# A change to a kernel

A Trainium2 kernel in raw Bass. Each change is traced through the code before it is run; then its result is given, and at the end why.

## The inputs

From the reference program:

~~~python
D_MODEL = 1024
BATCH = 1
SEQ = 1024
DEPTH = 1
DEC_BATCH = 8
DEC_SEQ = 8
PAST_LEN = 4096
PAGE_SIZE = 128
HEAD_DIM = 64
MIX_WIDTH = D_MODEL
RWKV_WIDTH = MIX_WIDTH // 2
ATTN_WIDTH = MIX_WIDTH - RWKV_WIDTH
RWKV_HEADS = RWKV_WIDTH // HEAD_DIM
ATTN_HEADS = ATTN_WIDTH // HEAD_DIM
DECAY_LORA = 32
AAA_LORA = 32
GATE_LORA = 96
RWKV_PROJ = 3 * RWKV_WIDTH + DECAY_LORA + AAA_LORA + GATE_LORA
IN_PROJ = RWKV_PROJ + 3 * ATTN_WIDTH
DILATED = ((128, 1), (512, 4), (2048, 16))
WIN_MAX = 2048
ROPE_THETA = 10000.0
N_GROUPS = 4
EXPERTS_PER_GROUP = 8
N_EXPERTS = N_GROUPS * EXPERTS_PER_GROUP
TOP_K_INNER = 2
EXPERT_FF = 256
PLE_DIM = 256
RMS_EPS = 1e-6
LNX_EPS = 1e-5 * HEAD_DIM
NEG_INF = -1e30
kernel_name = 'hymba_rwkv7_dilated_hmoe_step'
~~~

The reference program's inputs, by name, type and shape:

~~~text
x_prompt: float32 [1, 1024, 1024]
x_sample: float32 [8, 8, 1024]
cache_k_win: float32 [1, 8, 2048, 8, 64]
cache_v_win: float32 [1, 8, 2048, 8, 64]
state_wkv: float32 [1, 8, 8, 64, 64]
state_shift: float32 [1, 8, 1696]
p_prompt: float32 [1, 1, 1024, 256]
p_sample: float32 [1, 8, 8, 256]
norm_mix: float32 [1, 1024]
w_in: float32 [1, 1024, 3232]
mu_shift: float32 [1, 1696]
decay_w0: float32 [1, 512]
decay_w2: float32 [1, 32, 512]
iclr_a0: float32 [1, 512]
iclr_a2: float32 [1, 32, 512]
gate_g2: float32 [1, 96, 512]
k_k: float32 [1, 512]
k_a: float32 [1, 512]
r_k: float32 [1, 8, 64]
lnx_w: float32 [1, 512]
lnx_b: float32 [1, 512]
attn_out_norm: float32 [1, 512]
w_out: float32 [1, 1024, 1024]
norm_ffn: float32 [1, 1024]
router_group_w: float32 [1, 1024, 4]
router_group_b: float32 [1, 4]
router_expert_w: float32 [1, 1024, 32]
router_expert_b: float32 [1, 32]
expert_w_gate: float32 [1, 32, 1024, 256]
expert_w_up: float32 [1, 32, 1024, 256]
expert_w_down: float32 [1, 32, 256, 1024]
norm_ple: float32 [1, 1024]
ple_gate_w: float32 [1, 1024, 1024]
ple_proj: float32 [1, 256, 1024]
norm_final: float32 [1024]
~~~

## The kernel

This version passes the check below. Parts that the changes do not touch are left out, as marked.

~~~python
import numpy as np
import concourse.bass as bass
from concourse import mybir
from contextlib import ExitStack
D = 1024
KD = D // 128
S = 1024
NB, NT = 8, 8
TS = NB * NT
T = S + TS
CW = 64
NC = S // CW
NCH = NC + 1
H, E = 8, 64
RW = H * E
J = H // 2
LORA = 160
RP = 3 * RW + LORA
IP = RP + 3 * RW
TT = 9
CHUNKS = [(0, 352), (352, 352), (704, 384)]
# ... lines 22 to 52 left out
def raw_out(act, bank, n, raw, rows=128):
# ... lines 54 to 60 left out
def inputs(nc, g):
    with ExitStack() as ctx:
        sb = lambda n, s: ctx.enter_context(nc.sbuf_tensor(n, s, f32))
        sem = g.sems["inputs"].__getitem__
        bank = g.bank
# ... lines 66 to 70 left out
        edge, ends = g.edges[:, 3 * J:3 * J + 2, :], g.ends[:, 3 * J:3 * J + 2, :]
        rows = (128, 32)
        x_in = [sem(f"x{i}") for i in range(6)]
        squared, summed, meaned, rooted, normed, w_in, done, evac, tail, tail_evac, first, mixed, mixed_b, params = (
            sem(n) for n in NAMES["inputs"][6:])
        with nc.Block() as block:
# ... lines 77 to 100 left out
            def _(act):
                def squares(n, ks):
# ... lines 103 to 218 left out
def rwkv(nc, g):
    with ExitStack() as ctx:
        sb = lambda n, s: ctx.enter_context(nc.sbuf_tensor(n, s, f32))
# ... lines 222 to 238 left out
        st, w0t = sb("st", [128, 2, E]), sb("w0t", [128, E])
# ... lines 240 to 243 left out
        bank = g.bank
# ... lines 245 to 250 left out
        sn = flat(wt[:, :, :])[:, 0:NB * E].rearrange("p (b e) -> p b e", b=NB)
        yT, cen, squares = kk, flat(xb[:, :, :]), tmp
# ... lines 253 to 262 left out
        PER = {"z": 10, "x": 10, "t": 8}
# ... lines 264 to 266 left out
        turned_piece = lambda n: (SUBS[n][0], min(SUBS[n][1], NC - SUBS[n][0]))
# ... lines 268 to 275 left out
        at = {z: x for x, z in enumerate(SLOTS)}
        hs = lambda hh: slice(64 * hh, 64 * hh + 64)
        qs = lambda hh, c: hs(hh if c % 2 == 0 else 1 - hh)
# ... lines 279 to 284 stand in the diff
        def jobs(j):
# ... lines 286 to 304 left out
        s = g.sems["rwkv"] | g.sems["early"]
# ... lines 306 to 311 left out
        with nc.Block() as block:
            @block.sync
            def _(sp):
# ... lines 315 to 329 left out
                load_wg(0)
# ... lines 331 to 348 stand in the diff
                        next_w3("r", jn)
# ... lines 350 to 352 left out
                    if jn == J - 1:
                        for q in "rkv":
                            sp.wait_ge(s[q + "_mm"], 3 * J)
# ... lines 356 to 365 stand in the diff
            @block.tensor
            def _(pe):
# ... lines 368 to 372 left out
                def spread(of, out, part):
                    for tt in range(4 * part, min(4 * part + 4, TT)):
                        n = rows_of(tt)
                        for h in range(2):
                            mm = pe.matmul(out[E * h:E * h + E, 128 * (tt % 4):128 * (tt % 4) + n],
# ... lines 378 to 385 left out
                def job(j, q, n, rows=range(KD)):
# ... lines 387 to 391 left out
                    if rows[0] == 0 and i >= 3:
                        qb, nb, pb = todo[i - 3]
                        if pb is None:
                            pe.wait_ge(s["t_ev"], nb + 1)
                        else:
                            pe.wait_ge(s[qb + "_ev"], 3 * pb + nb + 1)
                    elif rows[0] == 0 and j == J:
                        pe.wait_ge(s["t_ev"], 6)
# ... lines 400 to 410 left out
                def attention_part(h):
# ... lines 412 to 416 left out
                    if h == 0:
                        pe.wait_ge(g.qkv_in, 16)
                        pe.wait_ge(s["b_xev"], PER["x"] * J)
                        pe.wait_ge(s["b_tev"], PER["t"] * J)
                    if kd == 0 and at_ >= 3:
                        qb, nb, pb = todo[at_ - 3]
                        if pb is None:
                            pe.wait_ge(s["t_ev"], 3 * (qb == "h") + nb + 1)
# ... lines 425 to 427 left out
                    if kd == KD - 1:
                        mm.then_inc(s["t_mm"], 1)
                def slot(j, x):
# ... lines 431 to 470 left out
                    elif z[0] == "bonus":
                        a, w = CHUNKS[z[1]]
                        pe.wait_ge(s["a_rkr"], j + 1)
                        mm = pe.matmul(out[:, 0:w], g.headones[:, :], tmp[:, a:a + w], start=True, stop=True)
                    elif z[0] == "gm":
                        pe.wait_ge(s["a_bk"], j + 1)
# ... lines 477 to 485 left out
                    elif z[0] == "v":
                        pe.wait_ge(s["a_v"], j + 1)
# ... lines 488 to 515 left out
                def between(j):
                    jn, jp = after(j), before(j)
                    ahead, behind = jn is not None, jp is not None
# ... lines 519 to 526 left out
                    if 0 <= j < J:
                        pe.wait_ge(s["b_xev"], PER["x"] * (j + 1))
                        pe.wait_ge(s["b_tev"], PER["t"] * (j + 1))
                        pe.wait_ge(s["v_ev"], 3 * j + 3)
                    if ahead and j <= 0:
# ... lines 532 to 534 left out
                    for n in range(3):
                        if ahead and n:
# ... lines 537 to 555 stand in the diff
                        for part in range(3):
                            spread(stat, bank[NORM_SPREAD[part]], part).then_inc(s["d_bc"], 1)
                    for n in range(6):
                        if ahead:
                            job(j, "r", n // 2, halves[n % 2])
                        if behind and n == 1:
# ... lines 562 to 564 left out
                        if ahead and n == 1:
                            pe.wait_ge(s["a_sq"], jn + 1)
                            if behind:
                                pe.wait_ge(s["d_bcx"], 3 * jp + 1)
                            head_sums(tmp, bank[7]).then_inc(s["a_ss"], 1)
                        if ahead and n == 3:
                            pe.wait_ge(s["a_rec"], jn + 1)
                            if behind:
                                pe.wait_ge(s["d_bcx"], 3 * jp + 3)
                            for part in range(3):
                                spread(kstat, bank[KEY_SPREAD[part]], part).then_inc(s["a_nb"], 1)
# ... lines 576 to 580 left out
                def products_am(j):
                    pe.wait_ge(s["a_k"], j + 1)
# ... lines 583 to 595 left out
                def inverse_part(j, h):
# ... lines 597 to 600 left out
                    elif kind == "z":
                        pe.wait_ge(s["b_tev"], PER["t"] * j + 2 * (lv - 1) + sub + 1)
                    elif kind == "x":
                        if lv == 0:
                            pe.wait_ge(s["b_initx"], 2 * j + sub + 1)
                        pe.wait_ge(s["b_zev"], PER["z"] * j + 2 * lv + sub + 1)
                    else:
                        pe.wait_ge(s["b_xev"], PER["x"] * j + 2 * lv + sub + 1)
# ... lines 609 to 624 left out
                def step_u(j, c):
# ... lines 626 to 628 left out
                    if c < NC:
                        pe.wait_ge(s["c_sev"], (NC + 1) * j + c + 1)
# ... lines 631 to 635 left out
                    mm.then_inc(s["c_u"], 1)
# ... lines 637 to 639 left out
                    if c == 8:
                        pe.wait_ge(s["c_yev"], 2 * j + 1)
                    if c == NC:
                        pe.wait_ge(s["c_sev"], (NC + 1) * (j + 1))
                    for hh in range(2):
                        if c < NC:
                            pe.matmul(yout(c, hh), st[hs(hh), c % 2, :], query[hs(hh), c, :], start=True, stop=False)
                        else:
                            pe.matmul(yout(c, hh), g.ident[hs(hh), hs(hh)], w0s[hs(hh), 1, :, :], start=True, stop=False)
                def step_state(j, c):
                    pe.wait_ge(s["c_uev"], NCH * j + c + 1)
                    pe.wait_ge(s["c_uev1"], NCH * j + c + 1)
                    if c < NC:
                        for hh in range(2):
                            mm = pe.matmul(bank[2][hs(hh), SC], bkt[:, c, hh, :], uv[:, c, hh, :], start=False, stop=True)
                        mm.then_inc(s["c_s"], 1)
# ... lines 656 to 661 stand in the diff
                    def parts(n):
                        for h in todo[:n]:
# ... lines 664 to 675 left out
                    pe.wait_ge(s["a_query"], jp + 1)
# ... lines 677 to 679 left out
                    for c in range(NCH):
                        step_u(jp, c)
                        parts(1)
                        if j < J - 1 and c == 14:
                            pe.wait_ge(s["b_xev"], PER["x"] * (j + 1))
                            pe.wait_ge(s["b_tev"], PER["t"] * (j + 1))
# ... lines 686 to 698 left out
                        if j == J and c < 7:
                            attention_part(3 * KD + 2 * c + 1)
# ... lines 701 to 706 stand in the diff
                        mm = pe.matmul(bank[3][hs(hh), :], bkt[:, NC, hh, :], uvm[:, hh, :, :], start=True, stop=True)
                    mm.then_inc(s["c_s"], 1)
                pe.wait_ge(s["ready"], 1)
# ... lines 710 to 714 left out
            def _(act):
                def shift_out(j, q, n, b):
                    a, w = CHUNKS[n]
# ... lines 718 to 726 left out
                def attention_out(m):
                    i, n = m // 3, m % 3
                    a, w = CHUNKS[n]
                    act.wait_ge(s["t_mm"], m + 1)
                    act.activation((g.qr, g.kr)[i][:, a:a + w], bank[job_bank(J - 1, "qh"[i], n)][:, 0:w], ACT.Copy).then_inc(s["t_ev"], 1)
                def between(j):
                    jn, jp = after(j), before(j)
                    ahead, behind, own = jn is not None, jp is not None, 0 <= j < J
# ... lines 735 to 742 left out
                    def side(z):
# ... lines 744 to 746 left out
                        if z[0] == "start":
                            end = act.activation(w0s[:, :, :, :].rearrange("p a b t -> p b a t"),
                                                 b[:, 0:128].rearrange("p (b a t) -> p b a t", b=NB, a=2), ACT.Copy)
                        elif z[0] == "turn":
                            end = act.activation(w0t[:, :], b[:, 0:E], ACT.Copy)
                        elif z[0] in ("bk", "v"):
                            c0, c1 = 4 * z[1], min(4 * z[1] + 4, NCH)
                            if z[0] == "bk":
                                end = act.activation(bkt[:, c0:c1, :, :].rearrange("p c h e -> p (c h e)"), b[:, 0:128 * (c1 - c0)], ACT.Copy)
                            else:
                                for i in range(min(2, c1 - c0)):
                                    to = uv[64:128, c0 + i:c1:2, :, :].rearrange("p c h e -> p c (h e)")
                                    end = act.activation(to, b[64 * i:64 * i + 64, 0:128 * to.shape[1]].rearrange("p (c x) -> p c x", x=128), ACT.Copy)
# ... lines 760 to 766 stand in the diff
                        act.wait_ge(s["a_ar1"], j + 1)
                        act.activation(query[:, :, :], ar[:, :, 1, :], ACT.Copy).then_inc(s["a_query"], 1)
                    if ahead:
# ... lines 770 to 772 left out
                    if ahead and jn:
                        act.wait_ge(s["a_v"], jn)
                        act.wait_ge(s["a_rkr"], jn)
                        out("k", 0)
                    if ahead:
# ... lines 778 to 781 left out
                    if j == J - 1:
                        act.wait_ge(s["a_rkr"], J)
# ... lines 784 to 794 stand in the diff
                    if ahead and not jn:
# ... lines 796 to 798 left out
                    if ahead:
                        act.wait_ge(s["a_cum"], jn + 1)
                        act.activation(gain_before[:, :], cumb[:, :], ACT.Exp, scale=-LOGC)
                        out("k", 1)
                    if behind:
                        act.wait_ge(s["d_eps"], jp + 1)
                        act.activation(stat[:, :], stat[:, :], ACT.Sqrt).then_inc(s["d_root"], 1)
# ... lines 806 to 808 left out
                    if ahead:
# ... lines 810 to 812 left out
                        act.activation(gain[:, :], cum[:, :], ACT.Exp, scale=-LOGC).then_inc(s["a_exp"], 1)
                        act.wait_ge(s["a_kk"], jn + 1)
                        act.activation(tmp[:, :], kk[:, :], ACT.Square).then_inc(s["a_sq"], 1)
# ... lines 816 to 822 left out
                    if ahead:
                        act.wait_ge(s["a_max"], jn + 1)
                        act.activation(kstat[:, :], kstat[:, :], ACT.Sqrt).then_inc(s["a_root"], 1)
# ... lines 826 to 877 left out
            def _(dve):
# ... lines 879 to 890 left out
                        dve.tensor_copy(g.ends[:, J * KIND[q] + j, :], raw[:, S::NT + 1]).then_inc(s["ends"], 1)
# ... lines 892 to 902 left out
                    dve.tensor_tensor(cumb[:, :], cum[:, :], lw[:, :], ALU.subtract).then_inc(s["a_cum"], 1)
# ... lines 904 to 914 left out
                def between(j):
                    jn, jp = after(j), before(j)
                    ahead, behind, own = jn is not None, jp is not None, 0 <= j < J
# ... lines 918 to 960 left out
                        dve.tensor_scalar(stat[0:64, 16:18], bank[3][0:64, 16:18], 1.0 / E, LNX_EPS, ALU.mult, ALU.add).then_inc(s["d_eps"], 1)
# ... lines 962 to 971 left out
                    if behind:
                        for n, (a, w) in enumerate(SPANS):
                            dve.wait_ge(s["d_bc"], 3 * jp + n + 1)
                            dve.scalar_tensor_tensor(out=cen[:, a:a + w], in0=cen[:, a:a + w], scalar=param("lnx_w", jp),
                                                     in1=bank[NORM_SPREAD[n]][:, 0:w], op0=ALU.mult, op1=ALU.mult).then_inc(s["d_bcx"], 1)
# ... lines 977 to 980 left out
                    if behind:
                        dve.drain()
                        for n, (a, w) in enumerate(CHUNKS):
                            dve.wait_ge(s["g_mm"], 3 * jp + n + 1)
                            dve.tensor_tensor(cen[:, a:a + w], cen[:, a:a + w], bank[job_bank(j, "g", n)][:, 0:w], ALU.mult).then_inc(s["g_ev"], 1)
                    if ahead:
                        dve.wait_ge(s["a_ss"], jn + 1)
                        dve.tensor_scalar(kstat[:, 0:16], bank[7][:, 0:16], 1e-24, None, ALU.max)
                        dve.tensor_scalar(kstat[0:64, 16:18], bank[7][0:64, 16:18], 1e-24, None, ALU.max).then_inc(s["a_max"], 1)
# ... lines 990 to 992 left out
                    if ahead:
                        dve.wait_ge(s["a_root"], jn + 1)
                        dve.reciprocal(kstat[:, :], kstat[:, :]).then_inc(s["a_rec"], 1)
                    if own:
                        pairs(3)
                    if ahead:
                        for n, (a, w) in enumerate(SPANS):
                            dve.wait_ge(s["a_nb"], 3 * jn + n + 1)
                            dve.tensor_tensor(kk[:, a:a + w], kk[:, a:a + w], bank[KEY_SPREAD[n]][:, 0:w], ALU.mult).then_inc(s["a_nbx"], 1)
# ... lines 1002 to 1010 left out
                    if ahead:
                        if own:
                            wait_made(dve, j, at[("v", 4)])
                            dve.wait_ge(s["a_query"], j + 1)
                        dve.drain()
                        dve.wait_ge(s["a_exp"], jn + 1)
                        dve.scalar_tensor_tensor(out=ar[:, :, 0, :], in0=c3(kk[:, :]), scalar=-1.0, in1=c3(gain_before[:, :]), op0=ALU.mult, op1=ALU.mult)
                        dve.tensor_tensor(bk[:, :, 0, :], c3(tmp[:, :]), c3(gain_inv[:, :]), ALU.mult).then_inc(s["a_k"], 1)
                        dve.tensor_tensor(bk[:, :, 1, :], c3(k[:, :]), c3(gain_inv[:, :]), ALU.mult).then_inc(s["a_bk"], 1)
# ... lines 1020 to 1022 left out
                        dve.tensor_tensor(ar[:, :, 1, :], c3(r[:, :]), c3(gain[:, :]), ALU.mult).then_inc(s["a_ar1"], 1)
                        dve.scalar_tensor_tensor(out=tmp[:, :], in0=r[:, :], scalar=param("r_k", jn), in1=k[:, :], op0=ALU.mult, op1=ALU.mult).then_inc(s["a_rkr"], 1)
                        shift_in(jn, "v", 0)
                        shift_in(jn, "v", 1)
                def first_parts(j):
                    cs = lambda sub: slice(8 * sub, 8 * sub + 8)
                    x = xa[j % 2]
                    for sub in range(2):
# ... lines 1031 to 1033 left out
                        dve.tensor_tensor(x[:, cs(sub), :], b3(bank[MB[sub]], 8), br(g.m_level[:, 0, :], 8), ALU.mult)
                        dve.tensor_tensor(alow[:, cs(sub), :], b3(bank[EB[sub]], 8), br(g.m_low[:, 0, :], 8), ALU.mult)
# ... lines 1036 to 1042 stand in the diff
                    for sub in range(2):
                        dve.tensor_tensor(xb[:, cs(sub), :], xb[:, cs(sub), :], br(g.m_eye[:, :], 8), ALU.add).then_inc(s["b_initx"], 1)
                def inverse_out(j, h):
                    sub, lv, kind = h % 2, level(h), kind_of(h)
                    ev, od = b3(bank[EB[sub]], 4), b3(bank[OB[sub]], 4)
                    dve.wait_ge(s["b_" + kind], PER[kind] * j + 2 * lv + sub + 1)
# ... lines 1049 to 1060 left out
                def inverse_and_steps(j):
                    jp = before(j)
                    todo = list(range(PARTS)) if j < J else []
                    def parts(n):
                        for h in todo[:n]:
                            inverse_out(j, h)
# ... lines 1067 to 1073 stand in the diff
                        shift_in(j, "v", 2).then_inc(s["a_v"], 1)
                    if jp is None:
                        parts(PARTS)
                        return
                    for c in range(NCH):
                        dve.wait_ge(s["c_u"], NCH * jp + c + 1)
                        dve.tensor_copy(uv[0:64, c, 1, :], bank[1][0:64, 0:E]).then_inc(s["c_uev1"], 1)
                        parts(1)
                        if c < NC:
                            dve.wait_ge(s["c_s"], (NC + 1) * jp + c + 1)
                            dve.tensor_scalar(st[:, (c + 1) % 2, :], bank[2][:, SC], chunk_gain[:, jp % 2, c:c + 1], None, ALU.mult).then_inc(s["c_sev"], 1)
                        parts(1)
                    dve.drain()
                    dve.wait_ge(s["c_uev"], NCH * (jp + 1))
                    dve.wait_ge(s["c_y"], NCH * (jp + 1))
# ... lines 1089 to 1091 left out
                    last.then_inc(s["c_um"], 1)
                    dve.wait_ge(s["c_s"], (NC + 1) * (jp + 1))
                    dve.tensor_tensor(sn[:, :, :], bank[3][:, :].rearrange("p (b e) -> p b e", b=NB), s0[jp % 2][:, :, :], ALU.add)
                    dve.drain()
                    dve.tensor_tensor(sn[:, :, :], sn[:, :, :], seq_gain[:, jp % 2, :].unsqueeze(2).broadcast_to([128, NB, E]), ALU.mult).then_inc(s["d_in"], 1)
# ... lines 1097 to 1101 left out
                dve.memset(raw_r[:, 0:1], 0.0).then_inc(s["ready"], 1)
# ... lines 1103 to 1107 left out
SCALE = E ** -0.5
NSEL = 1280
KB = NSEL // 128
def attention(nc, g):
# ... lines 1112 to 1119 stand in the diff
        qr, kr = g.qr[:, 0:T], g.kr
        vt = sb("vt", [128, TT, 128])
# ... lines 1122 to 1133 left out
        s = g.sems["attention"]
# ... lines 1135 to 1137 left out
        TURNS = [(0, 4), (4, 4), (8, 3)]
# ... lines 1139 to 1152 left out
        for x, z in enumerate(slots):
# ... lines 1154 to 1158 left out
        def wait_slot_read(pe, j, x):
            pe.wait_ge(free[x % 2], uses(x % 2) * j + x // 2 + 1)
# ... lines 1161 to 1168 stand in the diff
                for j in range(J):
                    sp.wait_ge(s["q_done"], 2 * j + 2)
                    sp.dma_start(g.o_kT[128 * j:128 * j + 128, :], kr[:, :]).then_inc(s["q_outs"], 16)
                    sp.wait_ge(s["v_ev"], 3 * j + 3)
                    sp.dma_start(g.o_v[0:S, :].rearrange("(t p) c -> p t c", p=128)[:, :, 128 * j:128 * j + 128], vt[:, 0:8, :]).then_inc(s["q_outs"], 16)
                    sp.dma_start(g.o_v[S:T, 128 * j:128 * j + 128], vt[0:64, 8, :]).then_inc(s["q_outs"], 16)
                    sp.wait_ge(s["d_scored"], j + 1)
                    sp.dma_start(g.cache[:, :], g.d_vcj[j]).then_inc(s["vc_in"], 16)
                    if j + 1 < J:
                        sp.wait_ge(s["v_mm"], 3 * j + 3)
                        sp.dma_start(w3[:, :, :, :], g.d_wqkv[j + 1]).then_inc(s["q_w"], 16)
# ... lines 1180 to 1196 stand in the diff
                pool.drain()
                pool.memset(qd[:, :, :, :], 0.0).then_inc(s["zeroed"], 1)
                g.clear(pool, "feed_forward")
            @block.tensor
            def _(pe):
                def project(j):
                    if j:
                        pe.wait_ge(s["q_w"], 16 * j)
                    else:
                        pe.wait_ge(g.qkv_in, 16)
                    for i in range(2 if j else 0):
                        for n, (a, w) in enumerate(CHUNKS):
                            if i and n:
                                pe.wait_ge(free[n - 1], uses(n - 1) * j)
                            for k in range(KD):
# ... lines 1212 to 1218 stand in the diff
                                if j:
                                    pe.wait_ge(s["q_ev"], 6 * (j - 1) + 3 * n + c + 1)
                                pe.matmul(bank[QK[n][c]][:, 0:w], rot[:, :], (qr, kr)[n][:, a:a + w], start=True, stop=True).then_inc(s["q_rot"], 1)
# ... lines 1222 to 1401 left out
            def _(dve):
# ... lines 1403 to 1463 left out
                def decode_pick(j):
# ... lines 1465 to 1467 left out
                    dve.wait_ge(s["d_valued"], j + 1)
# ... lines 1469 to 1479 stand in the diff
                    for i in range(8):
# ... lines 1481 to 1500 left out
G, EPG, NE, FF = 4, 8, 32, 256
# ... lines 1502 to 1506 left out
NW, NX = 4, 3
# ... lines 1508 to 1510 left out
TURNS = [(e,) for e in range(SINGLES - 4 * len(PAIRED))]
# ... lines 1512 to 1514 left out
IN_TURN = [e for places in TURNS for e in places]
load_of = {e: n for n, e in enumerate(IN_TURN)}
turn_of = lambda e: next(u for u, places in enumerate(TURNS) if e in places)
# ... lines 1518 to 1520 left out
WSIZE = 2 * KD * FF + 2 * D
def rows_of(t):
    return min(128, T - 128 * t)
def split_weights(x):
    gate, up, down = x[:, 0:KD * FF], x[:, KD * FF:2 * KD * FF], x[:, 2 * KD * FF:WSIZE]
# ... lines 1526 to 1539 left out
def feed_forward(nc, g):
    with ExitStack() as ctx:
        sb = lambda n, s, d=f32: ctx.enter_context(nc.sbuf_tensor(n, s, d))
        bank = g.bank
# ... lines 1544 to 1584 left out
        s = g.sems["feed_forward"]
        kept, w_in, wd_in, xg_in = ([s[f"{n}{i}"] for i in range(m)] for n, m in (("kept", 3), ("w", NW), ("wd", NW), ("x", NX)))
        LOADS = ((gain, g.d_ffn_gain), (wr, g.d_wr), (br, g.d_br), (upper, g.d_upper), (iota, g.d_iota),
                 (w4, g.d_w4), (w32, g.d_w32), (fixed, g.d_fixed), (i32t, g.d_i32t), (valid, g.d_valid), (tokv, g.d_tokv), (pad_a, g.d_pad_a))
        with nc.Block() as block:
            @block.sync
            def _(sp):
                for dst, src in LOADS:
                    if dst is i32t:
                        sp.wait_ge(s["summed"], 1)
                    sp.dma_start(dst, src).then_inc(s["consts"], 16)
# ... lines 1596 to 1598 left out
                for t in range(TT):
                    sp.wait_ge(s["xnorm"], t + 1)
                    sp.dma_start(g.xn[128 * t:128 * t + 128, :], xn[:, t % 3, :]).then_inc(kept[t % 3], 16)
# ... lines 1602 to 1608 left out
                for u in range(turn_of(IN_TURN[NE - NW - 1]) + 2):
                    for m in (load_of[e] + NW for e in TURNS[u]):
                        if m < NE:
                            which = sp.value_load(order[0:1, IN_TURN[m]:IN_TURN[m] + 1], min_val=0, max_val=NE - 1)
                            sp.wait_ge(s["up"], u + 1)
                            load_chosen_up(sp, g, weights[m % NW], which, w_in[m % NW])
                    for m in (load_of[e] + NW for e in TURNS[u - 1] if u):
                        if m < NE:
# ... lines 1617 to 1624 stand in the diff
                pool.memset(g.h[64:128, TT - 1, :], 0.0).then_inc(s["zeroed"], 1)
                for i in range(3):
                    pool.wait_ge(kept[i], 16 * len(range(i, TT, 3)))
                pool.wait_ge(s["idx"], 1)
                for u, places in enumerate(TURNS):
                    if u == next(n for n, places in enumerate(TURNS) if max(places) >= NW):
# ... lines 1631 to 1633 left out
                    for i, e in enumerate(places):
# ... lines 1635 to 1638 left out
            def _(pe):
                def project(t):
                    r = rows_of(t)
                    for part, rows in ((0, g.rwT), (1, g.attT)):
# ... lines 1643 to 1651 left out
                        for i in range(2):
                            if t:
                                pe.wait_ge(s["evicted"], 4 * (t - 1) + 2 * part + i + 1)
                            for k in range(J):
# ... lines 1656 to 1662 stand in the diff
                                mm = pe.matmul(bank[2 * part + i][:, :], rows[:, k, 128 * t:128 * t + 128], wo[:, J * part + k, 512 * i:512 * i + 512],
                                               start=(k == 0), stop=(k == J - 1))
# ... lines 1665 to 1714 left out
                def up(u):
# ... lines 1716 to 1739 left out
                def down(u):
# ... lines 1741 to 2056 left out
def later_passes(nc, g):
    with ExitStack() as ctx:
        sb = lambda n, s, d=f32: ctx.enter_context(nc.sbuf_tensor(n, s, d))
        bank = g.bank
# ... lines 2061 to 2183 left out
def finish(nc, g):
    with ExitStack() as ctx:
        sb = lambda n, s: ctx.enter_context(nc.sbuf_tensor(n, s, f32))
        sem = g.sems["finish"].__getitem__
        bank = g.bank
# ... lines 2189 to 2318 left out
CACHE_POSITIONS = [x for x in range(1536) if x % 16 < 8] + list(range(1536, 2048))
def masks():
# ... lines 2321 to 2336 left out
    rot = np.zeros((128, 128))
# ... lines 2338 to 2342 left out
    count = log_count(np.arange(128)[:, None] + (S - 128) - np.arange(S)[None, :])
    r = np.arange(128)
    mcache = log_count(2048 + (r % NT)[:, None] - np.array(CACHE_POSITIONS)[None, :])
    token = NT * (r // 16) + r % NT
    own = np.arange(TS)[None, :]
    mnew = np.where(token[:, None] // NT == own // NT, log_count(token[:, None] % NT - own % NT), -8e30)
# ... lines 2349 to 2356 left out
    return dict(routing, mcache=f(mcache), mnew=f(mnew), own_tok=f(token[:, None] == own), own_half=f(own_half), cos=f(np.cos(ang)), sin=f(np.sin(ang)), rot=f(rot), count=f(count), m_low=f(low), m_level=f(level), m_pair=f(pair), m_seq=f(mseq), m_eye=f(two(s == t)),
                keep=f(np.broadcast_to(keep, (128, T))), ones=f(np.ones((128, 128))), headones=f(p // E == q // E), ident=f(p == q),
                center=f((p == q) - (p // E == q // E) / E), headsel=f(p // E == np.arange(2)[None, :]))
def lay_out(i):
# ... lines 2361 to 2383 left out
    return dict(masks(), kcj=kcj, wqkv=wqkv, wrkv=wrkv, x=x, wout=c(a["w_out"][0]), ffn_gain=over(a["norm_ffn"][0]), final_gain=over(a["norm_final"]),
# ... lines 2385 to 2388 left out
                edges=c(edges), stT=c(a["state_wkv"][0].transpose(1, 3, 0, 2).reshape(RW, NB * E)))
OUTS = dict(ends=(128, 3 * J + 2, 1 + NB), pwkv=(RW, E), swkv=(RW, NB * E), kT=(RW, T), v=(T, RW), y=(T, D))
NAMES = dict(
# ... lines 2392 to 2402 stand in the diff
    feed_forward="summed meaned rooted gained projected evicted added zeroed squared f_meaned f_rooted consts xnorm turned evac logits lev "
                 "p_in shifted exped counted ranked placed found idx ordered p_done p_out "
                 "x_turned xev up silu gated h_turned h down yev stored0 stored1 kept0 kept1 kept2 w0 w1 w2 w3 wd0 wd1 wd2 wd3 x0 x1 x2",
    later_passes="tok_in zero_in scat idx_in x_in turned xev up silu h down yev stored w0 w1 rows combined y0 y1",
    finish="gain_in combined squared meaned rooted normed turned evac gates sigd updated y_squared y_meaned y_rooted y_ready outs y0 y1 y2 y3")
NAMES = {stage: names.split() for stage, names in NAMES.items()}
class Parts:
    def __init__(self):
        self.sems, self.held = {}, {}
    def take(self, nc, stage):
        self.held[stage] = ExitStack()
        self.sems[stage] = {n: self.held[stage].enter_context(nc.semaphore(f"{stage}_{n}")) for n in NAMES[stage]}
# ... lines 2415 to 2417 left out
    def clear(self, pool, *stages):
        for stage in stages:
            for semaphore in self.sems[stage].values():
                pool.sem_clear(semaphore)
def build(nc, g):
    with ExitStack() as ctx:
        sb = lambda n, s, d=f32: ctx.enter_context(nc.sbuf_tensor(n, s, d))
        g.bank = [ctx.enter_context(nc.psum_tensor(f"bank{i}", [128, 512], f32)) for i in range(8)]
        for stage in ("early", "kept", "inputs", "rwkv"):
# ... lines 2427 to 2432 stand in the diff
            def _(pool):
# ... lines 2434 to 2437 left out
        g.xn = nc.dram_tensor("xn_rows", (TT * 128, D), f32, kind="Internal").ap()
        g.rw = nc.dram_tensor("rw_rows", (RW, T), f32, kind="Internal").ap()
        g.yb = nc.dram_tensor("y_rows", (sum(CAPS), D), f32, kind="Internal").ap()
        g.yb2 = nc.dram_tensor("y_rows_later", (NE * CAP, D), f32, kind="Internal").ap()
        g.h = sb("h", [128, TT, D])
        g.ss = sb("ss", [128, TT])
        with ExitStack() as mix:
            sm = lambda n, s, d=f32: mix.enter_context(nc.sbuf_tensor(n, s, d))
# ... lines 2446 to 2451 stand in the diff
                g.constants = [(g.ident[:, :], g.d_ident)]
                g.headones, g.center, g.headsel = se("headones", [128, 128]), se("center", [128, 128]), se("headsel", [128, 2])
                g.m_low, g.m_level, g.m_pair = se("m_low", [128, 2, CW]), se("m_level", [128, 7, CW]), se("m_pair", [128, 2, 128])
                g.m_seq, g.m_eye, g.keep = se("m_seq", [128, NB]), se("m_eye", [128, CW]), se("keep", [128, T])
                g.constants += [(g.headones[:, :], g.d_headones), (g.center[:, :], g.d_center), (g.headsel[:, :], g.d_headsel), (g.m_low[:, :, :], g.d_m_low), (g.m_level[:, :, :], g.d_m_level),
                                (g.m_pair[:, :, :], g.d_m_pair), (g.m_seq[:, :], g.d_m_seq), (g.m_eye[:, :], g.d_m_eye), (g.keep[:, :], g.d_keep)]
                g.ends, g.edges = se("ends", [128, 3 * J + 2, 1 + NB]), se("edges", [128, 3 * J + 2, NB])
# ... lines 2459 to 2487 left out
def kernel(**inputs):
# ... lines 2489 to 2499 left out
    ends = np.asarray(r["out_ends"]).transpose(1, 0, 2).reshape(-1, 1 + NB)[:RP]
# ... lines 2501 to 2508 left out
~~~

## The check

Each version is built for the chip and then run in the instruction-level simulator with its race detector on. The run must end, and the outputs must be finite and agree with the reference within bounds. A version can fail by a data race, a semaphore race, a deadlock, NaN or inf, wrong values, a read of memory that it has not written, or a refusal by the build. The simulator fills memory that was never written with NaN and refuses most reads of bytes that still belong to an earlier tile.

## Change 1, to the kernel above

~~~diff
--- before.py
+++ after.py
@@ -279,6 +279,7 @@
         both = lambda x: x.rearrange("p a t -> p (a t)")
         SC = slice(448, 512)
         CENTER, NORM_SPREAD, KEY_SPREAD = (7, 2, 3), (7, 2, 3), (2, 3, 7)
+        center_bank = lambda j, n: bank[(7, 1, 0)[n] if j == J - 1 else CENTER[n]]
         param = lambda name, j: g.prm[:, PC[name] + j:PC[name] + j + 1]
         before = lambda j: j - 1 if j >= 1 else None
         after = lambda j: j + 1 if j + 1 < J else None
@@ -331,18 +332,26 @@
                 load_wg(1)
                 for j in range(-1, J + 1):
                     jn, jp = after(j), before(j)
+                    if j == J:
+                        sp.wait_ge(s["a_rkr"], J)
+                        sp.wait_ge(s["b_xev"], PER["x"] * J)
+                        sp.wait_ge(s["b_tev"], PER["t"] * J)
+                        sp.dma_start(g.cos, g.d_cos).then_inc(g.turn_in, 16)
+                        sp.dma_start(g.sin, g.d_sin).then_inc(g.turn_in, 16)
+                        sp.wait_ge(s["c_sev"], (NC + 1) * (J - 1) + NB + 4)
+                        sp.dma_start(g.rot, g.d_rot).then_inc(g.turn_in, 16)
                     if jp is not None:
                         sp.wait_ge(s["c_sev"], (NC + 1) * (jp + 1))
-                        sp.dma_start(g.o_pwkv[128 * jp:128 * jp + 128, :], st[:, NC % 2, :]).then_inc(s["c_outs"], 16)
+                        sp.dma_start(g.o_pwkv[128 * jp:128 * jp + 128, :], st[:, NC % 2, :]).then_inc(g.c_outs, 16)
                         sp.wait_ge(s["d_in"], jp + 1)
-                        sp.dma_start(g.o_swkv[128 * jp:128 * jp + 128, :], sn[:, :, :].rearrange("p b v -> p (b v)")).then_inc(s["c_outs"], 16)
+                        sp.dma_start(g.o_swkv[128 * jp:128 * jp + 128, :], sn[:, :, :].rearrange("p b v -> p (b v)")).then_inc(g.c_outs, 16)
                         if jp + 2 < J:
                             load_s0(jp + 2)
                     if jn is not None:
                         next_w3("k", jn)
                     if jp is not None:
                         sp.wait_ge(s["g_ev"], 3 * jp + 3)
-                        sp.dma_start(g.rw[128 * jp:128 * jp + 128, :], cen).then_inc(s["rw_out"], 16)
+                        sp.dma_start(g.rw[128 * jp:128 * jp + 128, :], cen).then_inc(g.rw_out, 16)
                         if jp + 2 < J:
                             load_wg(jp + 2)
                     if jn is not None:
@@ -356,10 +365,7 @@
                         sp.dma_start(g.w3[:, :], g.d_wqkv[0].rearrange("p k i c -> p (k i c)")).then_inc(g.qkv_in, 16)
                     if jn == J - 1:
                         sp.wait_ge(s["ends"], 3 * J)
-                        sp.dma_start(g.o_ends, g.ends[:, :, :]).then_inc(s["out_ends"], 16)
-                sp.wait_ge(s["out_ends"], 16)
-                sp.wait_ge(s["c_outs"], 32 * J)
-                sp.wait_ge(s["rw_out"], 16 * J)
+                        sp.dma_start(g.o_ends, g.ends[:, :, :]).then_inc(g.out_ends, 16)
             @block.gpsimd
             def _(pool):
                 g.clear(pool, "attention")
@@ -537,19 +543,15 @@
                             job(j, "w", n)
                             job(j, "a", n)
                         group(n)
-                    if behind:
-                        pe.wait_ge(s["c_yev"], 2 * (jp + 1))
-                        pe.wait_ge(s["c_last"], jp + 1)
-                        for n, (a, w) in enumerate(CHUNKS):
-                            if n == 2:
-                                pe.wait_ge(s["d_in"], jp + 1)
-                            pe.matmul(bank[CENTER[n]][:, 0:w], g.center[:, :], yT[:, a:a + w], start=True, stop=True).then_inc(s["d_mean"], 1)
+                    if behind and ahead or j == J - 1:
+                        centers(jp)
                     for n in range(6):
                         if ahead and j >= 0 and n >= 2:
                             job(j, "k", n // 2, halves[n % 2])
                         group(3 + n)
                         if behind and n == 3:
                             pe.wait_ge(s["d_sq"], 3 * jp + 3)
+                            pe.wait_ge(s["d_in"], jp + 1)
                             head_sums(squares, bank[3]).then_inc(s["d_var"], 1)
                     if behind:
                         pe.wait_ge(s["d_rec"], jp + 1)
@@ -656,6 +658,14 @@
                     for hh in range(2):
                         mm = pe.matmul(yout(c, hh), uv[:, c, hh, :], gm[:, c, hh, CW:128], start=False, stop=True)
                     mm.then_inc(s["c_y"], 1)
+                def centers(jp):
+                    for n, (a, w) in enumerate(CHUNKS):
+                        pe.wait_ge(s["c_yev"], 2 * jp + min(n + 1, 2))
+                        if n == 2:
+                            pe.wait_ge(s["c_last"], jp + 1)
+                            if jp < J - 1:
+                                pe.wait_ge(s["d_in"], jp + 1)
+                        pe.matmul(center_bank(jp, n)[:, 0:w], g.center[:, :], yT[:, a:a + w], start=True, stop=True).then_inc(s["d_mean"], 1)
                 def inverse_and_steps(j):
                     jp = before(j)
                     todo = list(range(PARTS)) if j < J else []
@@ -701,6 +711,8 @@
                     if j == J - 1:
                         attention_part(6)
                         attention_part(7)
+                    if j == J:
+                        centers(jp)
                     pe.wait_ge(s["c_um"], jp + 1)
                     pe.wait_ge(s["c_yev"], 2 * (jp + 1))
                     for hh in range(2):
@@ -760,7 +772,7 @@
                         else:
                             c0, m = SUBS[z[1]] if z[0] == "bv" else turned_piece(z[1])
                             if z == ("turned", 0) and behind:
-                                act.wait_ge(s["c_outs"], 32 * (jp + 1))
+                                act.wait_ge(g.c_outs, 32 * (jp + 1))
                             end = act.activation((bv if z[0] == "bv" else wt)[:, c0:c0 + m, :], b[:, 0:m * CW].rearrange("p (c x) -> p c x", c=m), ACT.Copy)
                         end.then_inc(free[x % 2], 1)
                     if own:
@@ -784,11 +796,11 @@
                         attention_out(0)
                     if behind:
                         if jp:
-                            act.wait_ge(s["rw_out"], 16 * jp)
+                            act.wait_ge(g.rw_out, 16 * jp)
                         for n, (a, w) in enumerate(CHUNKS):
                             act.wait_ge(s["d_mean"], 3 * jp + n + 1)
-                            act.activation(squares[:, a:a + w], bank[CENTER[n]][:, 0:w], ACT.Square)
-                            act.activation(cen[:, a:a + w], bank[CENTER[n]][:, 0:w], ACT.Copy).then_inc(s["d_sq"], 1)
+                            act.activation(squares[:, a:a + w], center_bank(jp, n)[:, 0:w], ACT.Square)
+                            act.activation(cen[:, a:a + w], center_bank(jp, n)[:, 0:w], ACT.Copy).then_inc(s["d_sq"], 1)
                     if own:
                         side(("bk", 0))
                         side(("v", 0))
@@ -1036,7 +1048,7 @@
                         dve.drain()
                         dve.tensor_tensor(x[:, cs(sub), :], x[:, cs(sub), :], br(g.m_eye[:, :], 8), ALU.add)
                         if sub == 0 and j >= 2:
-                            dve.wait_ge(s["rw_out"], 16 * (j - 1))
+                            dve.wait_ge(g.rw_out, 16 * (j - 1))
                         dve.tensor_tensor(xb[:, evens(sub), :], b3(bank[EB[sub]], 8)[:, 0:8:2, :], br(g.m_level[:, 5, :], 4), ALU.mult)
                         dve.tensor_tensor(xb[:, odds(sub), :], b3(bank[OB[sub]], 4), br(g.m_level[:, 5, :], 4), ALU.mult).then_inc(s["b_init"], 1)
                     dve.drain()
@@ -1067,7 +1079,7 @@
                         del todo[:n]
                     if jp is not None:
                         if jp:
-                            dve.wait_ge(s["c_outs"], 32 * jp)
+                            dve.wait_ge(g.c_outs, 32 * jp)
                         dve.memset(st[:, 0, :], 0.0).then_inc(s["c_sev"], 1)
                     if j < J:
                         first_parts(j)
@@ -1112,8 +1124,8 @@
     with ExitStack() as ctx:
         sb = lambda n, s: ctx.enter_context(nc.sbuf_tensor(n, s, f32))
         bank = g.bank
-        cos, sin = sb("cos", [128, T]), sb("sin", [128, T])
-        rot, count = sb("rot", [128, 128]), sb("count", [128, S])
+        cos, sin, rot = g.cos, g.sin, g.rot
+        count = sb("count", [128, S])
         mcache, mnew = sb("mcache", [128, NSEL]), sb("mnew", [128, TS])
         own_tok, own_half = sb("own_tok", [128, TS]), sb("own_half", [128, 2, 128])
         w3 = g.w3[:, :].rearrange("p (k i c) -> p k i c", i=3, k=KD)
@@ -1161,8 +1173,7 @@
         with nc.Block() as block:
             @block.sync
             def _(sp):
-                for dst, src in ((cos, g.d_cos), (sin, g.d_sin), (rot, g.d_rot), (count, g.d_count), (mcache, g.d_mcache),
-                                 (mnew, g.d_mnew), (own_tok, g.d_own_tok)):
+                for dst, src in ((count, g.d_count), (mcache, g.d_mcache), (mnew, g.d_mnew), (own_tok, g.d_own_tok)):
                     sp.dma_start(dst[:, :], src).then_inc(s["tables"], 16)
                 sp.dma_start(own_half[:, :, :], g.d_own_half).then_inc(s["tables"], 16)
                 sp.dma_start(g.cache[:, :], g.d_kcj[0]).then_inc(s["k_in"], 16)
@@ -1180,17 +1191,18 @@
                         sp.wait_ge(s["d_valued"], j + 1)
                         sp.dma_start(g.cache[:, :], g.d_kcj[j + 1]).then_inc(s["k_in"], 16)
                 sp.wait_ge(s["v_mm"], 3 * J)
-                sp.dma_start(g.rwT[:, 3:J, :], g.rw.rearrange("(j p) t -> p j t", p=128)[:, 3:J, :]).then_inc(g.rw_in, 16)
                 sp.dma_start(g.h[:, 0:8, :], g.d_x[0:S, :].rearrange("(t p) d -> p t d", p=128)).then_inc(g.x_in, 16)
                 sp.dma_start(g.h[0:TS, 8, :], g.d_x[S:T, :]).then_inc(g.x_in, 16)
                 sp.wait_ge(s["s_qk"], 8 * J)
                 sp.wait_ge(s["d_scored"], J)
                 sp.wait_ge(s["q_outs"], 48 * J)
-                sp.dma_start(g.rwT[:, 0:3, :], g.rw.rearrange("(j p) t -> p j t", p=128)[:, 0:3, :]).then_inc(g.rw_in, 16)
+                sp.wait_ge(g.rw_out, 16 * J)
+                sp.dma_start(g.rwT[:, :, :], g.rw.rearrange("(j p) t -> p j t", p=128)).then_inc(g.rw_in, 16)
                 sp.wait_ge(s["d_valued"], J)
                 for k in range(KD):
                     sp.dma_start(g.wo[:, k, :], g.d_wout[128 * k:128 * k + 128, :]).then_inc(g.wo_in[k], 16)
-                sp.wait_ge(s["q_outs"], 48 * J)
+                sp.wait_ge(g.c_outs, 32 * J)
+                sp.wait_ge(g.out_ends, 16)
             @block.gpsimd
             def _(pool):
                 pool.memset(vt[64:128, TT - 1, :], 0.0)
@@ -1212,7 +1224,7 @@
                                 mm = pe.matmul(bank[QK[i][n]][:, 0:w], w3[:, k, i, :], g.uT[:, k, a:a + w], start=(k == 0), stop=(k == KD - 1))
                             mm.then_inc(s["q_mm"], 1)
                     if j == 0:
-                        pe.wait_ge(s["tables"], 128)
+                        pe.wait_ge(g.turn_in, 48)
                     for n, (t0, m) in enumerate(VJ):
                         if n < 2:
                             for c, (a, w) in enumerate(CHUNKS):
@@ -1469,11 +1481,13 @@
                     dve.scalar_tensor_tensor(out=picked[:, :, :], in0=bank[2][:, 0:256].rearrange("p (a c) -> p a c", a=2), scalar=drtotal[:, 0:1],
                                              in1=own_half[:, :, :], op0=ALU.mult, op1=ALU.mult).then_inc(s["d_pick"], 1)
                 dve.wait_ge(s["zeroed"], 1)
-                dve.wait_ge(s["tables"], 128)
+                dve.wait_ge(g.turn_in, 48)
                 for j in range(J):
                     if j >= 2:
                         add_squares(j - 1)
                     rotate(j)
+                    if j == 0:
+                        dve.wait_ge(s["tables"], 80)
                     soften(j, 0)
                     soften(j, 1)
                     decode_soften(j)
@@ -1617,8 +1631,10 @@
                             which = sp.value_load(order[0:1, IN_TURN[m]:IN_TURN[m] + 1], min_val=0, max_val=NE - 1)
                             sp.wait_ge(s["down"], u)
                             load_chosen_down(sp, g, weights[m % NW], which, wd_in[m % NW])
-                sp.wait_ge(s["down"], turn_of(IN_TURN[NE - 3]) + 1)
+                sp.wait_ge(s["down"], turn_of(IN_TURN[NE - 4]) + 1)
                 for k in range(KD):
+                    if k == WSIZE // D:
+                        sp.wait_ge(s["up"], turn_of(IN_TURN[NE - 3]) + 1)
                     sp.dma_start(g.wp[:, k, :], g.d_pgate[128 * k:128 * k + 128, :]).then_inc(g.wp_in[k], 16)
             @block.gpsimd
             def _(pool):
@@ -1656,7 +1672,7 @@
                                 if t == 0 and i == 0:
                                     if part == 0:
                                         if k == 0:
-                                            pe.wait_ge(g.rw_in, 32)
+                                            pe.wait_ge(g.rw_in, 16)
                                         pe.wait_ge(g.wo_in[k], 16)
                                     else:
                                         pe.wait_ge(s["gained"], k + 1)
@@ -2392,11 +2408,11 @@
     early="s_const k_mm w3_r w3_k w3_v wwa_in0 edges",
     inputs="x0 x1 x2 x3 x4 x5 squared summed meaned rooted normed w_in done evac tail tail_evac first mixed mixed_b params",
     rwkv="wwa_in1 wg_in0 wg_in1 s0_in0 s0_in1 v_mm r_mm w_mm a_mm g_mm k_ev v_ev r_ev w_ev a_ev g_ev "
-                 "ends out_ends a_cum a_kk a_sq a_ss a_max a_root a_rec a_nb a_nbx a_exp a_k a_bk a_v a_rkr a_ar1 a_query "
+                 "ends a_cum a_kk a_sq a_ss a_max a_root a_rec a_nb a_nbx a_exp a_k a_bk a_v a_rkr a_ar1 a_query "
                  "b_am b_init b_initx b_slot b_free0 b_free1 b_z b_zev b_x b_xev b_t b_tev "
-                 "c_u c_uev c_uev1 c_s c_sev c_y c_yev c_last c_um c_outs "
-                 "d_in d_mean d_sq d_var d_eps d_root d_rec d_bc d_bcx rw_out ready t_mm t_ev",
-    kept="qkv_in mixed_in rw_in wo0 wo1 wo2 wo3 wo4 wo5 wo6 wo7 wp0 wp1 wp2 wp3 wp4 wp5 wp6 wp7",
+                 "c_u c_uev c_uev1 c_s c_sev c_y c_yev c_last c_um "
+                 "d_in d_mean d_sq d_var d_eps d_root d_rec d_bc d_bcx ready t_mm t_ev",
+    kept="qkv_in mixed_in rw_in turn_in c_outs rw_out out_ends wo0 wo1 wo2 wo3 wo4 wo5 wo6 wo7 wp0 wp1 wp2 wp3 wp4 wp5 wp6 wp7",
     attention="tables q_w q_mm q_ev q_rot q_done qd_done v_mm v_ev q_outs k_in vc_in zeroed "
                  "s_qk s_neg s_exp s_rt s_slot s_free0 s_free1 s_pv s_oev sq_done "
                  "d_scored d_read d_raised d_exped d_valued d_pick",
@@ -2427,6 +2443,7 @@
             g.take(nc, stage)
         g.s_const = g.sems["early"]["s_const"]
         g.qkv_in, g.x_in, g.rw_in = (g.sems["kept"][n] for n in ("qkv_in", "mixed_in", "rw_in"))
+        g.turn_in, g.c_outs, g.rw_out, g.out_ends = (g.sems["kept"][n] for n in ("turn_in", "c_outs", "rw_out", "out_ends"))
         g.wo_in, g.wp_in = ([g.sems["kept"][f"{n}{k}"] for k in range(KD)] for n in ("wo", "wp"))
         with nc.Block() as block:
             @block.gpsimd
@@ -2446,6 +2463,8 @@
             g.w3 = sm("w3", [128, 3 * KD * 128])
             g.mixed = sm("mixed", [128, (2 * J + 1) * T])
             g.qr, g.kr = g.mixed[:, 0:T + 1 + NB], g.mixed[:, T + 1 + NB:2 * T + 1 + NB]
+            g.cos, g.sin = g.mixed[:, 3 * T:4 * T], g.mixed[:, 7 * T:8 * T]
+            g.rot = g.mixed[:, 2 * T + 1 + NB + NB * E:2 * T + 1 + NB + NB * E + 128]
             with ExitStack() as early:
                 se = lambda n, s, d=f32: early.enter_context(nc.sbuf_tensor(n, s, d))
                 g.uT = g.h[:, :, :].rearrange("p t d -> p (t d)")[:, 0:KD * T].rearrange("p (k t) -> p k t", k=KD)
~~~

### Trace

1. The diff in order.
- `center_bank`: banks (7, 1, 0) for the last pair, (7, 2, 3) otherwise.
- rwkv sync: `g.cos`, `g.sin` and `g.rot` load at `j == J` on `g.turn_in`. `c_outs`, `rw_out` and `out_ends` become kept semaphores. Three closing waits go.
- PE: `centers` moves for the last pair, and `d_in` is added before `head_sums`.
- ACT and DVE: renames, and the new center banks.
- attention: tables shrink to five DMAs, the `rwT` loads merge, and new waits appear.
- feed_forward: the `wp` waits change, and `rw_in` goes from 32 to 16.
- names and build: semaphores move, and three views of `g.mixed` are added.

2. Calls of `centers`, J = 4. In `between`, `behind and ahead or j == J - 1` is true for j = 1, 2, 3, so jp = 0, 1, 2. For j = 4 `ahead` is false, and `inverse_and_steps(4)` calls `centers(3)`. Each pair gets three `d_mean` increments, 12 in all. ACT waits `3 * jp + n + 1` and reads `center_bank(jp, n)`, the same bank that PE wrote. The counts agree.

3. Does `centers(3)` read yT too early? Chunk 0 is columns 0 to 351, inside the first eight steps, and waits for `c_yev` 7. Chunk 1 is 352 to 703 and waits for 8. Chunk 2 waits for 8 and for `c_last` 4. For jp = 0 each wait is 1, 2, 2. These match the two-part evacuation of y.

4. Are banks 7, 1 and 0 free there? Bank 1 holds the output of `step_u`, read as `bank[1][0:64, 0:E]`. PE waits for `c_uev` and `c_uev1` at NCH * 3 + 17 in the last `step_state`, so both readers have finished. ACT's `attention_out` reads the attention parts through `job_bank`, whose definition is left out. The printed lines show no user of banks 0 or 7 at that point, and no collision can be shown.

5. Does bank 3 lose a guard? For jp = 3 the center no longer waits for `d_in`, but it also no longer writes bank 3. The added `pe.wait_ge(s["d_in"], jp + 1)` precedes `head_sums(squares, bank[3])`, so DVE's read of the state sums finishes first. For jp < 3, `n == 2` still waits for `d_in`. Chunk 1 in bank 2 gives up its `c_last` wait; who reads bank 2 for the last y is left out. The groups before it contain slots that wait for ACT's eviction of `start`, which sits later in ACT's queue. No fault follows.

6. New views of `g.mixed`, which has 9 * 1088 = 9792 columns. qr is 0 to 1096 and kr is 1097 to 2184. rot starts at 2176 + 9 + 512 = 2697 and ends at 2825. cos is 3264 to 4351, and sin is 7616 to 8703. None overlap and all lie in bounds. The 512 columns skipped between kr and rot are the size of `sn`, which is `flat(wt)[:, 0:NB * E]`; that places wt directly behind kr. The rot wait is `c_sev` 17 * 3 + 12 = 63, reached after the state of c = 10 is evicted, so the steps on wt blocks 8 and 9 are over.

7. `turn_in` gets three DMAs, 48, and both waiters ask for 48. tables gets count, mcache, mnew, own_tok and own_half, 80, and DVE asks for 80 before `soften`. `rw_in` gets one DMA, 16, and feed_forward asks for 16. All are full completion counts.

8. feed_forward: WSIZE // D = 6144 // 1024 = 6. Rows 0 to 5 of wp fill one weight slot, guarded by the down of load 28. Rows 6 and 7 are 2048 columns, the gate part of the next slot, guarded by `up` of load 29. If wp is laid over these slots, the reads are finished.

9. The removed waits. rwkv's sync queue ended with `out_ends` 16, `c_outs` 32 * J = 128 and `rw_out` 64. What did they protect besides the outputs? st is `sb("st", [128, 2, E])` on rwkv's own ExitStack, and `o_pwkv` reads `st[:, NC % 2, :]`. The stack is released after the block, and attention then allocates count, mcache, vt and more. The last `o_pwkv` DMA may still be reading when attention's first DMAs write.

10. Does anything else wait for those reads? ACT waits `g.c_outs` 32 * (jp + 1) only when `own` work exists, so at most 96. DVE waits `32 * jp`, at most 96 for jp = 3. The last pair's pair of DMAs, 97 to 128, is waited for only by the new `sp.wait_ge(g.c_outs, 32 * J)` at attention's very end. Both DMAs come from SP, but the Trainium skill's DMA page says that two DMAs on one queue are not ordered in completion, only the completion semaphore orders them.

11. sn as well: the last `o_swkv` reads sn, which step 6 places at about columns 2185 to 2696 of `g.mixed`. The merged load writes `g.rwT[:, :, :]`, 4 * T columns. The old split load held back blocks 0 to 2 until qr and kr were done, which points to rwT starting at the head of mixed. Before that load SP waits `s_qk`, `d_scored`, `q_outs` and now `g.rw_out` 64, but not `g.c_outs`. That semaphore comes after the load.

12. Likewise `g.ends` lives in the early stack and its DMA is now awaited only at the end. cen is `flat(xb)`; `rw_out` is awaited before the rwT load but not before attention's first writes. Whether attention's buffers land on these bytes depends on allocation lines that are left out.

13. Could a cycle arise? `centers(3)` waits for `c_yev` and `c_last`, which come from y evictions PE has already fed, before `c_um`. SP's new waits at j = 4 need only work already queued. None shows.

14. Weighing: counts, center banks and the wp split hold as far as printed. The weak place is the lifetime of st, sn, ends and cen under output DMAs whose waits moved past later writers. It needs overlapping addresses, which the stack reuse and the rwT span make likely. The forecast is a data race between a late output DMA's read and attention's write of the same SBUF bytes.

Verdict before the run: it fails with a data race (chance of passing: 42 in 100).

### Result

The version passed the check. It also gave the right result on a Trainium2 chip.

## Why change 1 passed

A near version failed with a data race:

~~~text
PsumBankConflict: PSUM bank conflict (core 0): PE WRITE(bank3) and the earlier DVE READ(bank3) both use PSUM bank 3, partitions 0-31, and nothing orders them: the earlier instruction is DVE instruction #738 and engine PE is only synchronized with DVE instructions through #737.
Prior Instruction I-7490 : DVE TensorTensor wait:S[rwkv_c_s]>=68 out=[dt.float32@mixed_set+2185:[[9792, 128], [1, 512]]] in=[dt.float32@bank3_set:[[512, 128], [1, 512]], dt.float32@s01_set:[[512, 128], [1, 512]]] op=AluOpType.add 
[cut]
~~~

From that version to this one:

~~~diff
--- before.py
+++ after.py
@@ -552,4 +552,5 @@
                         if behind and n == 3:
                             pe.wait_ge(s["d_sq"], 3 * jp + 3)
+                            pe.wait_ge(s["d_in"], jp + 1)
                             head_sums(squares, bank[3]).then_inc(s["d_var"], 1)
                     if behind:
@@ -1672,5 +1673,5 @@
                                     if part == 0:
                                         if k == 0:
-                                            pe.wait_ge(g.rw_in, 32)
+                                            pe.wait_ge(g.rw_in, 16)
                                         pe.wait_ge(g.wo_in[k], 16)
                                     else:
~~~

The place most open to a break is PSUM bank 3 for the last pair. DVE reads `bank[3][:, :]` when it adds the final state into `sn`, after `c_s` reaches 68, that is 17 * 4. PE later writes the same bank with `head_sums(squares, bank[3])`.

Before the change, the third center matmul wrote bank 3 behind a wait for `d_in`. Now `center_bank` gives the last pair banks 7, 1 and 0, and `centers` waits for `d_in` only `if jp < J - 1`. That protection is gone for jp = 3. The waits on `c_um` and `d_sq` do not replace it: `c_um` is raised before DVE's add, and `d_sq` comes from ACT.

The added `pe.wait_ge(s["d_in"], jp + 1)` waits for 4. DVE raises it on the multiply that follows the add, and the VectorE queue is strict FIFO.

For bank 3 the near version lacks only this wait. It also still waits for `rw_in` 32, which the one merged load of 16 cannot reach, but that would be a wait that never ends and not the fault reported. Its message names the DVE add with `S[rwkv_c_s]>=68` reading bank 3 and a PE write to bank 3, with PE ordered only through DVE #737 and the add being #738. The PE instruction's own line is cut, so `head_sums` is the likely writer. The skill's PSUM page makes such an overlap a collision on the chip; the near version on a chip is not run.

The trace in hindsight. Step 5 closed the real risk correctly. Step 10 went wrong in its inference, and steps 11 and 14 built on it. It took "two DMAs on one queue are not ordered in completion" as enough, but the hazard there is an earlier DMA's read of SBUF against a later write.

The DMA page says that when a later descriptor on one queue of one engine completes, an earlier one has finished reading. `o_pwkv`, `o_swkv` and the last `g.rw` store are issued in that order from SP, each over 128 partitions, so all use 16 engines. Step 11 named the wait for `g.rw_out` 64 before the rwT load; by that rule 64 also shows that `sn` and `st` have been read. For that load the wait on `g.c_outs` may therefore come later.

For st, ends and cen, step 14 called an overlap likely without an address, and weighed that suspicion as a finding. Whether attention's first writes, by DMA or by an engine, touch those bytes is not shown.

To carry over. When an output moves to another PSUM bank, check which later writer of the old bank relied on its wait. For an early SBUF source of a DMA, check whether a later DMA on the same queue and engines has completed, since that settles the earlier read.
